# A change to a kernel

A Trainium2 kernel in Tile. Each change is traced through the code before it is run; then its result is given, and at the end why.

## The inputs

From the reference program:

~~~python
D_MODEL = 1024
BATCH = 1
SEQ = 512
DEPTH = 1
DEC_BATCH = 8
DEC_SEQ = 1
PAST_LEN = 4096
PAGE_SIZE = 128
D_MIX = D_MODEL
D_ATT = D_MIX // 2
D_SSM = D_MIX - D_ATT
HEAD_DIM = 64
ATT_HEADS = D_ATT // HEAD_DIM
SSM_GROUP = 16
SSM_GROUPS = D_SSM // SSM_GROUP
SSM_STATE = 64
Q_BLOCK = 128
EPS = 1e-6
FGATE_BIAS_MIN = 4.0
FGATE_BIAS_MAX = 12.0
POOL_NUM = 5
POOL_DEN = 4
D_IN_PROJ = 4 * D_ATT + ATT_HEADS + 2 * D_SSM
kernel_name = "fox_s5_parallel_hybrid_step"
~~~

The reference program's inputs, by name, type and shape:

~~~text
x_prompt: float32 [1, 512, 1024]
x_sample: float32 [8, 1, 1024]
c_prompt: float32 [1, 1024]
c_sample: float32 [8, 1024]
cache_k: float32 [1, 320, 128, 8, 64]
cache_v: float32 [1, 320, 128, 8, 64]
cache_logf: float32 [1, 320, 128, 8]
state_ssm_re: float32 [1, 8, 32, 64]
state_ssm_im: float32 [1, 8, 32, 64]
page_table: int32 [8, 32]
g_norm: float32 [1, 1024]
w_ada: float32 [1, 1024, 3072]
b_ada: float32 [1, 3072]
w_in: float32 [1, 1024, 3080]
b_fgate: float32 [1, 8]
a_re: float32 [1, 32, 64]
a_im: float32 [1, 32, 64]
log_dt: float32 [1, 32]
b_re: float32 [1, 32, 64, 16]
b_im: float32 [1, 32, 64, 16]
c_re: float32 [1, 32, 16, 64]
c_im: float32 [1, 32, 16, 64]
d_skip: float32 [1, 32, 16]
w_glu: float32 [1, 512, 512]
b_glu: float32 [1, 512]
w_out: float32 [1, 1024, 1024]
g_final: float32 [1024]
~~~

## The kernel

This version passes the check below. Parts that the changes do not touch are left out, as marked.

~~~python
import math
from contextlib import ExitStack, nullcontext
import numpy as np
import concourse.bass as bass
import concourse.tile as tile
from concourse import mybir
from concourse._compat import with_exitstack
from concourse.masks import make_identity
F32 = mybir.dt.float32
BF16 = mybir.dt.bfloat16
F32R = mybir.dt.float32r
I32 = mybir.dt.int32
AF = mybir.ActivationFunctionType
OP = mybir.AluOpType
AX = mybir.AxisListType
PSUM = bass.MemoryType.PSUM
D = 1024
S = 512
B = 8
H = 8
HD = 64
NG = 32
NS = 64
GC = 16
T = 8
# ... lines 26 to 30 left out
FILL0 = 0
SHIFT = 0
# ... lines 33 to 38 left out
HPK = 0
HP = 1
HPF = 0
HPS = 0
HPV = 0
XPOS = (2, 4)
PR = lambda b, c: 4 * (c % 2) if b < 2 and (b or c > 2) else 0
# ... lines 46 to 51 stand in the diff
EPS = 1e-6
WIN = 3080
NEG = -1e30
def dap(t, off, dims):
    return bass.AP(tensor=t.tensor, offset=t.offset + off, ap=[list(d) for d in dims])
@with_exitstack
def tile_fox_s5_step(ctx, tc, x_prompt, x_sample, c_prompt, c_sample, cache_k, cache_v, cache_logf,
                     st_re, st_im, page_table, g_norm, w_ada, b_ada, w_in, b_fgate, a_re, a_im,
                     log_dt, b_re, b_im, c_re, c_im, d_skip, w_glu, b_glu, w_out, g_final,
                     y_p, y_s, k_p, v_p, lf_p, hr_p, hi_p, k_s, v_s, lf_s, hr_s, hi_s):
    nc = tc.nc
    ctx.enter_context(tc.manual_schedule(engines={mybir.EngineType.Pool, mybir.EngineType.SP}))
    V, A, P, PE, SP = nc.vector, nc.scalar, nc.gpsimd, nc.tensor, nc.sync
# ... lines 65 to 72 stand in the diff
    sa = tc.tile_pool(name="early", bufs=1)
    early_pool, sa = sa, sa.__enter__()
    tb = tc.tile_pool(name="setup", bufs=1)
    setup_pool, tb = tb, tb.__enter__()
    ps = ctx.enter_context(tc.tile_pool(name="ps", bufs=1, space=PSUM))
    def mmt(name="mm"):
        return ps.tile([128, 512], F32, name="mm", bufs=2)
    def trt():
        return ps.tile([128, 512], F32, name="tr", bufs=1)
    def s2t():
        return ps.tile([128, 2, 512], F32, name="s2", bufs=1)
    tbn = [0]
    def tbt():
        tbn[0] += 1
        return ps.tile([128, 512], F32, name=("dq", "pv")[tbn[0] % 2], bufs=1)
    def smt():
        return ps.tile([128, 512], F32, name="sm", bufs=1)
    def mm(out, lhsT, rhs, start=True, stop=True, **k):
        PE.matmul(out, lhsT, rhs, start=start, stop=stop, **k)
    def acopy(out, in_, scale=None):
        if scale is None:
# ... lines 94 to 99 stand in the diff
        return tb.tile([128, n], F32, name=name)
    lam = tb.tile([128, 2, NG], F32, name="lam")
    dt = ttile("dt")
    lrd = ttile("lrd")
    th = tb.tile([128, 2, NG], F32, name="th")
    nn = tb.tile([128, 2, NG], F32, name="nn")
    am1 = ttile("am1")
    t1 = ttile("t1")
    t2 = ttile("t2")
# ... lines 109 to 116 left out
    SP.dma_start(vec[0:64], dap(c_sample, 0, [[128, 64], [1, 128]]))
    A.dma_start(an[:, 0], dap(a_re, 0, [[NS, NG], [0, 2], [1, NS]]))
    SP.dma_start(vec[64:72], dap(c_prompt, 0, [[128, 8], [1, 128]]))
    A.dma_start(an[:, 1], dap(a_im, 0, [[NS, NG], [0, 2], [1, NS]]))
    SP.dma_start(ldt, dap(log_dt, 0, [[0, 128], [1, NG]]))
    A.dma_start(vec[72:80], dap(g_norm, 0, [[128, 8], [1, 128]]))
    SP.dma_start(xs64, dap(x_sample, 0, [[128, 64], [1, 128]]))
    A.dma_start(vec[80:84], dap(b_glu, 0, [[128, 4], [1, 128]]))
    SP.dma_start(bad, dap(b_ada, 0, [[128, 16], [1, 128]]))
    wada, xnat = [], []
    def xload():
        t = kva.tile([128, 2, D], F32, name="kv")
        SP.dma_start(t, dap(x_prompt, 256 * len(xnat) * D, [[D, 128], [128 * D, 2], [1, D]]))
        xnat.append(t)
    for i in range(8):
        if i == 1:
            for j, src in enumerate((c_re, c_im)):
# ... lines 134 to 157 stand in the diff
    make_identity(nc, ident)
    pcol = sa.tile([128, 1], F32, name="pcol")
    P.iota(pcol, pattern=[[1, 1]], base=0, channel_multiplier=1, allow_small_or_imprecise_dtypes=True)
    ones = cp.tile([128, 128], F32, name="ones")
    V.memset(ones, 1.0)
    bns = []
    for i, src in enumerate((b_re, b_im)):
        bn = sa.tile([NG, NS, GC], F32, name=f"bn{i}")
        P.dma_start(bn, dap(src, 0, [[NS * GC, NG], [GC, NS], [1, GC]]))
        bns.append(bn)
    bfr = cp.tile([8, 8], F32, name="bfr")
    P.dma_start(bfr, dap(b_fgate, 0, [[0, 8], [1, 8]]))
    bfc = cp.tile([8, 1], F32, name="bfc")
    P.dma_start(bfc, dap(b_fgate, 0, [[1, 8], [1, 1]]))
    h0n = tb.tile([128, 2, 2, NS], F32, name="h0n")
    for i, src in enumerate((st_re, st_im)):
        for gh in range(2):
            P.dma_start(h0n[:, i, gh], dap(src, 16 * gh * NS, [[NG * NS, 8], [NS, 16], [1, NS]]))
    dkk = tb.tile([128, 2, 4, GC], F32, name="dkk")
    for q in range(4):
        P.dma_start(dkk[32 * q:32 * q + 32], dap(d_skip, 4 * GC * q, [[0, 32], [16 * GC, 2], [GC, 4], [1, GC]]))
    tri = tb.tile([128, 128], F32, name="tri")
    P.affine_select(tri, ones, pattern=[[-1, 128]], compare_op=OP.is_gt, fill=0.0, base=0, channel_multiplier=1)
    identb = cp.tile([128, 128], BF16, name="identb")
    V.tensor_copy(identb, ident)
    maskb = cp.tile([128, 128], BF16, name="maskb")
    P.memset(maskb, 0.0)
    P.affine_select(maskb, maskb, pattern=[[-1, 128]], compare_op=OP.is_ge, fill=NEG, base=0, channel_multiplier=1)
    nhalf = cp.tile([128, 8], F32, name="nhalf")
    V.memset(nhalf, -0.5)
    s4 = cp.tile([128, 32], F32, name="s4")
# ... lines 189 to 193 left out
    for hf in range(2):
        V.tensor_reduce(oh[:, hf, 4 * hf:4 * hf + 4], ident.rearrange("p (r q h) -> p q r h", r=4, q=4),
                        axis=AX.XY, op=OP.add)
# ... lines 197 to 200 left out
    cs = cp.tile([128, 8, 32], F32, name="cs")
# ... lines 202 to 229 left out
    t = smt()
    mm(t[:, :B + 1], pgsel, rhs)
    pg4 = sa.tile([128, B + 1], F32, name="pg4")
    V.tensor_scalar(pg4, t[:, :B + 1], 4.0, None, op0=OP.mult)
# ... lines 234 to 236 left out
    V.tensor_scalar(rowf, pg4[:, :B], pm, None, op0=OP.add)
    lidx = cp.tile([128, B], I32, name="lidx")
    V.tensor_copy(lidx, rowf)
    kidx = cp.tile([128, B, 8], I32, name="kidx")
    for c in range(8):
        V.tensor_scalar(kidx[:, :, c], rowf, 8.0, float(c), op0=OP.mult, op1=OP.add)
    krows = cache_k.rearrange("a n p h d -> (a n p h d)").rearrange("(r x) -> r x", x=2048)
    vrows = cache_v.rearrange("a n p h d -> (a n p h d)").rearrange("(r x) -> r x", x=2048)
    lrows = cache_logf.rearrange("a n p h -> (a n p h)").rearrange("(r x) -> r x", x=256)
    def gather(out, rows, idx):
        return P.indirect_dma_start(out=out, out_offset=None, in_=rows,
                                    in_offset=bass.IndirectOffsetOnAxis(ap=idx, axis=0))
    suf = cp.tile([128, B, 33, H], F32, name="suf")
    for b in range(B):
# ... lines 251 to 261 stand in the diff
    V.tensor_mul(xsT, xsT, rs[:, None, :].to_broadcast([128, 8, 8]))
    with hp():
        msb = sm.tile([128, 512], F32, name="e2")
        acopy(msb, t)
        t = trt()
        for i in range(4):
            PE.transpose(t[:, 128 * i:128 * i + 128], msb[:, 128 * i:128 * i + 128], ident)
        tv = t.rearrange("p (b n r) -> p n b r", b=4, n=4)
        Am = tb.tile([128, 8, 9], F32, name="Am")
        Bm = tb.tile([128, 8, 9], F32, name="Bm")
        bv = bcol.rearrange("p (n b) -> p n b", n=4)
        V.tensor_tensor(Bm.rearrange("p (n b) r -> p n b r", n=2), tv[:, 0:2, :, 0:9],
                        bv[:, 0:2, :, None].to_broadcast([128, 2, 4, 9]), op=OP.add)
        V.tensor_tensor(Am.rearrange("p (n b) r -> p n b r", n=2), tv[:, 2:4, :, 0:9],
                        bv[:, 2:4, :, None].to_broadcast([128, 2, 4, 9]), op=OP.add)
# ... lines 277 to 295 stand in the diff
    V.tensor_copy(s4r, s4[:64])
# ... lines 297 to 305 stand in the diff
    for i in range(2):
        PE.transpose(t[:, 32 * i:32 * i + 32], an[:, i].rearrange("g a p -> g (a p)"), ident[:NG, :NG])
    V.tensor_copy(lam, t[:, 0:64].rearrange("p (i g) -> p i g", i=2))
    A.activation(dt, ldt, AF.Exp)
    V.tensor_mul(lrd, lam[:, 0], dt)
    V.tensor_mul(th[:, 0], lam[:, 1], dt)
    V.tensor_scalar(th[:, 1], th[:, 0], 8.0, None, op0=OP.mult)
    mag = tb.tile([128, 2, NG], F32, name="mag")
    A.activation(mag[:, 0], lrd, AF.Exp)
    A.activation(mag[:, 1], lrd, AF.Exp, scale=8.0)
    MAGIC = 12582912.0
    V.tensor_scalar(nn, th, 1.0 / (2 * math.pi), MAGIC, op0=OP.mult, op1=OP.add)
    V.tensor_scalar(nn, nn, MAGIC, None, op0=OP.subtract)
# ... lines 319 to 321 left out
    for c in (C1, C2, C3):
        V.scalar_tensor_tensor(th, nn, -c, th, op0=OP.mult, op1=OP.add)
    V.tensor_scalar(th, th, -3.1415925, 3.1415925, op0=OP.max, op1=OP.min)
    sn_t = tb.tile([128, 2, 2, NG], F32, name="sn_t")
    V.scalar_tensor_tensor(nn, th, -1.0, th, op0=OP.mult, op1=OP.min)
    V.tensor_scalar(nn, nn, math.pi / 2, None, op0=OP.add)
    A.activation(sn_t[:, :, 1], th, AF.Sin)
    A.activation(sn_t[:, :, 0], nn, AF.Sin)
    pw = tb.tile([128, T + 1, 2, NG], F32, name="pw")
# ... lines 331 to 390 left out
    sgn = tb.tile([128, 3, T + 1, NG], F32, name="sgn")
    V.tensor_scalar(sgn[0:64, 0], pw[0:64, :, 1], -1.0, None, op0=OP.mult)
    V.tensor_copy(sgn[64:128, 0], pw[64:128, :, 1])
    V.tensor_copy(sgn[0:64, 1], pw[0:64, :, 0])
    V.tensor_scalar(sgn[64:128, 1], pw[64:128, :, 1], -1.0, None, op0=OP.mult)
    V.tensor_scalar(sgn[0:64, 2], pw[0:64, :, 1], -1.0, None, op0=OP.mult)
    V.tensor_scalar(sgn[64:128, 2], pw[64:128, :, 0], -1.0, None, op0=OP.mult)
    cT = tb.tile([128, 2, NG, GC], F32, name="cT")
    for i in range(2):
        t = tbt()
        for q in range(4):
            PE.transpose(t[:NS, 128 * q:128 * q + 128], cn[:, i, q], ident)
        for gh in range(2):
            acopy(cT[NS * gh:NS * gh + NS, i].rearrange("p g h -> p (g h)"), t[:NS])
    tV = tB
    tC = tb.tile([128, NG, GC], F32, name="tC")
    for l in range(T + 1):
        e, tt = (V, tV) if l % 3 == 2 else (P, tC)
        o = CA[:, :, l]
        e.tensor_tensor(o, cT[:, 0], sgn[:, 1, l, :, None].to_broadcast([128, NG, GC]), op=OP.mult)
        e.tensor_tensor(tt, cT[:, 1], sgn[:, 2, l, :, None].to_broadcast([128, NG, GC]), op=OP.mult)
# ... lines 412 to 418 stand in the diff
    for pb in range(4):
        xx = xnat[pb // 2][:, pb % 2]
        acopy(xx, xx, scale=rsx[:, pb:pb + 1])
    for k in range(8):
# ... lines 423 to 432 stand in the diff
            bp = tb.tile([128, 4, T, GC], F32, name="bp", bufs=2)
            bq = tb.tile([128, 4, T, GC], F32, name="bq")
            for o, x, y in ((bp, Bst, pw[:, 0:T, 0, gs]), (bq, Bsw, sgn[:, 0, 0:T, gs])):
                V.tensor_tensor(o, x[:, gs, None, :].to_broadcast([128, 4, T, GC]),
                                y.rearrange("p l g -> p g l")[:, :, :, None].to_broadcast([128, 4, T, GC]), op=OP.mult)
            V.tensor_add(bp, bp, bq)
            t = tbt()
            for i in range(4):
                PE.transpose(t[:, 128 * i:128 * i + 128], bp[:, i].rearrange("p l h -> p (l h)"), ident)
            acopy(BA[q][:, 4 * gh:4 * gh + 4].rearrange("p g x -> p (g x)"), t)
    DD = tp.tile([128, 2, 4, 2, GC], F32, name="DD")
    for a in range(2):
        V.tensor_tensor(DD[:, :, :, a], dkk, s4[:, None, None, 16 - 16 * a:32 - 16 * a].to_broadcast([128, 2, 4, GC]),
                        op=OP.mult)
# ... lines 447 to 449 left out
    for gh in range(2):
        rows = slice(64 * gh, 64 * gh + 64)
        gs = slice(16 * gh, 16 * gh + 16)
# ... lines 453 to 455 left out
    Wt = tp.tile([128, 2, 16, NCH], F32, name="slotW")
# ... lines 457 to 463 left out
    while n < NCH:
# ... lines 465 to 470 left out
        xr, xi = Wt[:, 0, :, 0:n], Wt[:, 1, :, 0:n]
# ... lines 472 to 485 left out
    for i in range(2):
        PE.transpose(t[:, 128 * i:128 * i + 128], h0n[:, i].rearrange("p a b -> p (a b)"), ident)
# ... lines 488 to 497 left out
    lf = cp.tile([128, 40], F32, name="lf")
    def forget_gates():
        xf = tb.tile([128, 40], F32, name="xf")
        V.memset(xf, 0.0)
        t = trt()
        for k in range(8):
# ... lines 504 to 512 stand in the diff
        mm(t[:8], s4[:, 0:8], e)
        flT = sm.tile([8, 512], F32, name="e2")
        A.activation(flT, t[:8], AF.Identity, bias=bfc)
        t = trt()
        for i in range(4):
            PE.transpose(t[:, 8 * i:8 * i + 8], flT[:, 128 * i:128 * i + 128], ident[:8, :8])
# ... lines 519 to 522 left out
        V.scalar_tensor_tensor(z1, xf, -1.0, xf, op0=OP.mult, op1=OP.max)
        A.activation(z1, z1, AF.Exp, scale=-1.0)
        V.tensor_scalar(z2, z1, 2.0, None, op0=OP.add)
# ... lines 526 to 528 left out
        V.tensor_scalar(z3, z2, 1.0 / 15.0, None, op0=OP.mult)
        for c in (13, 11, 9, 7, 5, 3):
            V.scalar_tensor_tensor(z3, z3, 1.0 / c, z2, op0=OP.add, op1=OP.mult)
        V.scalar_tensor_tensor(z3, z3, 1.0, z1, op0=OP.add, op1=OP.mult)
        V.tensor_scalar(xf, xf, 0.0, None, op0=OP.min)
        V.scalar_tensor_tensor(lf, z3, -2.0, xf, op0=OP.mult, op1=OP.add)
        SP.dma_start(dap(lf_p, 0, [[8, 128], [1024, 4], [1, 8]]), lf[:, 0:32].rearrange("p (q h) -> p q h", h=8))
        SP.dma_start(dap(lf_s, 0, [[8, 8], [1, 8]]), lf[0:8, 32:40])
        lfm = tb.tile([8, B, H], F32, name="lfm")
        V.tensor_mul(lfm, ident[:8, 0:8, None].to_broadcast([8, B, H]), lf[0:8, None, 32:40].to_broadcast([8, B, H]))
        t = smt()
        mm(t[:, 0:64], tri, suf[:, :, 0], start=True, stop=False)
        mm(t[:, 0:64], ones[:8], lfm.rearrange("p b h -> p (b h)"), start=False, stop=True)
        V.tensor_copy(bias, t[:, 0:64].rearrange("p (b h) -> p b h", h=8))
    def suffix():
        for s in range(30, -1, -1):
            P.tensor_tensor(suf[:, :, s], suf[:, :, s], suf[:, :, s + 1], op=OP.add)
    mT = cp.tile([8, 8], F32, name="mT")
    sn = cp.tile([8, 8], F32, name="sn")
    den = cp.tile([128, B, H], F32, name="den")
    pv_t = [None]
    kvp = [0, None]
    m8p = [None, None]
    def kvt():
        n = kvp[0]
        kvp[0] += 1
        return (kvp[1] if kvp[1] is not None and n % 5 in (3, 4) else kva).tile([128, 2048], F32, name="kv")
    o_last = [None]
    sc_t = {}
# ... lines 558 to 575 stand in the diff
        for gh in range(2):
            for g in range(16):
                PE.transpose(t[:16, 8 * (2 * g + gh):8 * (2 * g + gh) + 8],
                             u_s[:, 256 * gh + 16 * g:256 * gh + 16 * g + 16], ident[:8, :8])
        V.tensor_copy(U[0:16, :, :, NCH:], t[:16, 0:256].rearrange("p (g a r) -> p g a r", g=16, a=2))
        for g4 in range(4):
            t = trt()
            for i in range(4):
                PE.transpose(t[:, 128 * i:128 * i + 128], X[:, 4 * g4 + i].rearrange("p l h -> p (l h)"), ident)
            acopy(U[:, 4 * g4:4 * g4 + 4, :, 0:NCH], t.rearrange("p (g a c) -> p g a c", g=4, a=2))
        yield
        Hst = m8.tile([128, NG, NCH + 1], F32, name="m8")
        V.memset(Hst[:, :, 0], 0.0)
        hs = tp.tile([128, NG, 8], F32, name="hs")
        Toep = []
        def toep(q):
            tq = tp.tile([128, 8, 128], F32, name=f"slotB{q}")
            Toep.append(tq)
            for gh in range(2):
                t = trt()
                mm(t, identb[0:1], identb[0:1, 32:33].to_broadcast([1, 512]), start=True, stop=False, skip_group_check=True)
                for j in range(4):
                    g = 16 * gh + 4 * q + j
                    for r in range(4):
                        o = t[32 * r:32 * r + 32, 128 * j + 32 * (3 - r):128 * j + 128]
                        mm(o, Bzf[:, 32 * g:32 * g + 32], CA[:, g, 0:2 * r + 2], start=False, stop=False,
                           skip_group_check=True)
                        mm(o[:, 16:], Bzf[:, 32 * g + 16:32 * g + 48], CA[:, g, 0:2 * r + 1], start=False, stop=False,
                           skip_group_check=True)
                        mm(o[:, 0:32], ident[32 * q:32 * q + 32, 32 * q:32 * q + 32],
                           DD[32 * q:32 * q + 32, gh, j].rearrange("p a h -> p (a h)"), start=False, stop=True,
                           skip_group_check=True)
                acopy(tq[:, 4 * gh:4 * gh + 4].rearrange("p g x -> p (g x)"), t)
        for q in range(4):
# ... lines 610 to 622 left out
            wr, wi = Wt[:, 0, 4 * q:4 * q + 4], Wt[:, 1, 4 * q:4 * q + 4]
# ... lines 624 to 665 left out
        V.tensor_mul(y_sv, y_sv, u_s)
        V.tensor_add(y_sv, y_sv, t[:8])
        yield
        Gx = tp.tile([128, T, 16, GC], F32, name="slotW")
        for q in range(4):
            t = trt()
            for j in range(4):
                for gh in range(2):
                    g = 16 * gh + 4 * q + j
                    o = t[64 * gh:64 * gh + 64, 128 * j:128 * j + 128]
                    mm(o, U[:, 4 * q + j, gh, 0:NCH], Toep[q][:, 4 * gh + j], start=True, stop=False)
                    mm(o, Hst[:, g, 0:NCH], CA[:, g, 1:], start=False, stop=True)
            A.activation(Gx[:, :, 4 * q:4 * q + 4].rearrange("p t g h -> p g t h"),
                         t.rearrange("p (g t h) -> p g t h", g=4, t=T), AF.Gelu_apprx_tanh)
        yield
        gT = m8.tile([128, 4, S], F32, name="m8")
        for blk in range(2):
            for t4 in range(2):
                t = trt()
                for i in range(4):
                    PE.transpose(t[:, 128 * i:128 * i + 128], Gx[:, 4 * t4 + i, 8 * blk:8 * blk + 8].rearrange("p g h -> p (g h)"), ident)
                for gh in range(2):
                    V.tensor_copy(gT[:, 2 * gh + blk].rearrange("p (c t) -> p c t", t=T)[:, :, 4 * t4:4 * t4 + 4],
                                  t.rearrange("p (t a c) -> p a c t", t=4, a=2)[:, gh])
# ... lines 690 to 735 stand in the diff
        V.tensor_copy(selq, ident[:8, 0:8, None].to_broadcast([8, 8, 64]))
        cum = ap.tile([8, S], F32, name="cum")
        t = trt()
        for i in range(4):
            PE.transpose(t[:8, 128 * i:128 * i + 128], lf[:, 8 * i:8 * i + 8], ident)
        V.tensor_tensor_scan(cum, ones[:8, 0:1].to_broadcast([8, S]), t[:8], 0.0, op0=OP.mult, op1=OP.add)
        qk = []
        for j in range(2):
            x = ap.tile([66, 2, S], F32, name=f"qa{j}")
            V.memset(x[64:66], (-1.0, 1.0)[j])
            qk.append(x)
        for m in range(4):
# ... lines 748 to 791 stand in the diff
            PE.transpose(t[:8, 0:128], rd.rearrange("p a b -> p (a b)"), ident)
            rT = sm.tile([8, 128], F32, name="rT")
            V.tensor_copy(rT, t[:8, 0:128])
            t = trt()
            for qb in range(4):
                mm(t[:, 128 * qb:128 * qb + 128],
                   selq[:, 2 * qb:2 * qb + 2].rearrange("p a b -> p (a b)"), rT)
            rz = sm.tile([128, 512], F32, name="e2")
            acopy(rz, t)
            V.tensor_mul(attT[:, m], o, rz)
            yield
    seq = []
    for i in range(8 * B + 8 + LAG):
        if i < 8 * B:
            seq.append(("k", i // 8, i % 8))
        if i >= 8 + LAG:
            seq.append(("v", (i - 8 - LAG) // 8, (i - LAG) % 8))
# ... lines 809 to 882 left out
    def merge():
        t = smt()
        mm(t[:8, 0:64], ones[:, 0:8], den.rearrange("p b h -> p (b h)"))
        ds = sm.tile([8, 8, 8], F32, name="rT")
# ... lines 887 to 905 left out
        za_s, v_sv = res["za_s"], res["v_sv"]
# ... lines 907 to 913 left out
        ab = sm.tile([128, 64], F32, name="rT")
# ... lines 915 to 928 left out
    mTs = hTs
    def samp_out(k0):
        es = []
        t = s2t()
        for n in range(2):
            w = res["wo"][2 * n + k0 // 4]
            for k in range(4):
                mm(t[32 * k:32 * k + 32, n], mTs[:, k0 + k], w[:, k])
            e = sm.tile([128, 512], F32, name="e2")
            if n:
                V.tensor_copy(e, t[:, n])
            else:
                acopy(e, t[:, n])
            es.append(e)
        t = trt()
        for n in range(2):
            mm(t[32 * n:32 * n + 32], s4, es[n])
        o = sm.tile([64, 512], F32, name="e2")
        V.tensor_mul(o, t[:64], res["gsb"])
        V.tensor_add(res["xs2"], res["xs2"], o)
        return o
# ... lines 950 to 964 stand in the diff
            if kd == "k" and c == 0:
                if b == 0:
                    with tc.high_priority():
                        dec_q(b)
                else:
                    dec_q(b)
# ... lines 971 to 974 left out
                with tc.high_priority():
                    (dec_k if kd == "k" else dec_v)(n)
            else:
                (dec_k if kd == "k" else dec_v)(n)
            if kd == "k" and c == 7:
                with (tc.high_priority() if b < HPS else nullcontext()):
# ... lines 981 to 1026 stand in the diff
        ssT = rp.tile([128, 4, S], F32, name="ssT")
        for m in range(4):
            t = mmt()
            for k in range(4):
                mm(t, wgl[:, k, 128 * m:128 * m + 128], gT[:, k], start=(k == 0), stop=(k == 3))
            A.activation(ssT[:, m], t, AF.Sigmoid, bias=bgl[:, m:m + 1])
            V.tensor_mul(ssT[:, m], ssT[:, m], gT[:, m])
            yield
        mix_s = rp.tile([8, 2, 512], F32, name="mix_s")
        A.activation(y_sv, y_sv, AF.Gelu_apprx_tanh)
        t = trt()
        for k in range(4):
            PE.transpose(t[:, 8 * k:8 * k + 8], y_sv[:, 128 * k:128 * k + 128], ident[:8, :8])
        gTs = sm.tile([128, 4, 32], F32, name="e2")
        V.memset(gTs, 0.0)
        V.tensor_copy(gTs[:, :, 0:8], t[:, 0:32].rearrange("p (k r) -> p k r", r=8))
        t = mmt()
        for k in range(4):
            mm(t[32 * k:32 * k + 32], gTs[:, k], wgl[:, k])
        e = sm.tile([128, 512], F32, name="e2")
        acopy(e, t)
        bgr = sm.tile([8, 512], F32, name="e2")
        A.dma_start(bgr, dap(b_glu, 0, [[0, 8], [1, 512]]))
        t = mmt()
        mm(t[:8], s4[:, 0:8], e)
        V.tensor_add(mix_s[:, 1], t[:8], bgr)
        A.activation(mix_s[:, 1], mix_s[:, 1], AF.Sigmoid)
        V.tensor_mul(mix_s[:, 1], mix_s[:, 1], y_sv)
# ... lines 1055 to 1105 stand in the diff
        A.dma_start(gfB, dap(g_final, 0, [[0, 128], [1, D]]))
        mix = [(attT if k < 4 else ssT)[:, k % 4] for k in range(8)]
        wo = raw
        yield
        gateB = ap.tile([128, 2, 512], F32, name="gateB")
        for n in range(2):
            t = mmt()
            mm(t, ident[32 * n:32 * n + 32, 32 * n + 8:32 * n + 9].to_broadcast([32, 128]), gsb[32 * n:32 * n + 32])
# ... lines 1114 to 1120 stand in the diff
            yo = xr[:, pb]
            for n in range(2):
                t = mmt()
                for k in (4, 5, 6, 7, 0, 1, 2, 3):
                    mm(t, mix[k][:, 128 * pb:128 * pb + 128], wo[2 * n + k // 4][:, k % 4],
                       start=(k == 4), stop=(k == 3))
                z = sm.tile([128, 512], F32, name="e2")
# ... lines 1128 to 1130 left out
                if n == 0:
                    fs = sm.tile([128, 2], F32, name="fs", bufs=4)
                A.activation(z, yh, AF.Square, accum_out=fs[:, n:n + 1])
                yield
            fin.append((pb, yo, fs))
        while gd_left[0]:
            yield
        merge()
        for pb, yo, fs in fin:
            P.tensor_tensor(fs[:, 0:1], fs[:, 0:1], fs[:, 1:2], op=OP.add)
            rstd(fs[:, 0:1], fs[:, 0:1], 1)
            V.scalar_tensor_tensor(yo, yo, fs[:, 0:1], gfB, op0=OP.mult, op1=OP.mult)
            SP.dma_start(dap(y_p, 128 * pb * D, [[D, 128], [1, D]]), yo)
# ... lines 1144 to 1153 left out
    kvp[1] = ctx.enter_context(tc.tile_pool(name="kvb", bufs=2, reuse_waits="tile"))
    m8p[0] = ctx.enter_context(tc.tile_pool(name="m8", bufs=2, reuse_waits="tile"))
    late = ctx.enter_context(tc.tile_pool(name="late", bufs=1, reuse_waits="tile"))
    y_sv, u_s = (svec(n, late) for n in ("y_sv", "u_s"))
# ... lines 1158 to 1160 left out
    st_pool = tc.tile_pool(name="st", bufs=1, reuse_waits="tile")
    m8p[1] = st_pool.__enter__()
    for _ in range(PRE):
        next(gd)
    for _ in range(G1):
        next(gp)
    for _ in range(D1):
        next(gd)
    for _ in range(G2):
# ... lines 1170 to 1189 left out
    A.activation(o, xs2, AF.Square, accum_out=fs)
    fold = sm.tile([64, 64], F32, name="rT")
# ... lines 1192 to 1206 left out
def build(inputs):
# ... lines 1208 to 1210 left out
    for name in _INS:
        a = np.ascontiguousarray(inputs[name])
        arrays[f"in_{name}_dram"] = a
        args.append(nc.dram_tensor(f"in_{name}_dram", a.shape, mybir.dt.from_np(a.dtype), kind="ExternalInput").ap())
    for i, shape in enumerate(_OUTS):
        args.append(nc.dram_tensor(f"out_{i}_dram", shape, F32, kind="ExternalOutput").ap())
# ... lines 1217 to 1224 left out
~~~

## The check

Each version is built for the chip and then run in the instruction-level simulator with its race detector on. The run must end, and the outputs must be finite and agree with the reference within bounds. A version can fail by a data race, a semaphore race, a deadlock, NaN or inf, wrong values, a read of memory that it has not written, or a refusal by the build. The simulator fills memory that was never written with NaN and refuses most reads of bytes that still belong to an earlier tile. Tile gives a tile its slot at its first write; tiles of one tag take their slots in the order in which the code first writes them, while other ready work may be reordered; a deadlock over slots is found when the kernel is built.

## Change 1, to the kernel above

~~~diff
--- before.py
+++ after.py
@@ -46,6 +46,8 @@
 AR = lambda b, c: 0
 WEN = "VVVV"
 PZC = 4
+LOP = lambda sec, p: False
+LOH = lambda k: False
 NCH = S // T
 NPG = 32
 NPOOL = 320
@@ -65,8 +67,7 @@
     WE = [{"V": V, "P": P}[c] for c in WEN]
     cp = ctx.enter_context(tc.tile_pool(name="consts", bufs=1))
     sm = ctx.enter_context(tc.tile_pool(name="small", bufs=2))
-    wp = ctx.enter_context(tc.tile_pool(name="w", bufs=3))
-    qkp = ctx.enter_context(tc.tile_pool(name="qk", bufs=2))
+    wp = ctx.enter_context(tc.tile_pool(name="w", bufs=2))
     tp = tc.tile_pool(name="tab", bufs=1, side="right")
     tab_pool, tp = tp, tp.__enter__()
     kva = ctx.enter_context(tc.tile_pool(name="kva", bufs=3))
@@ -94,6 +95,10 @@
             A.activation(out, in_, AF.Copy)
         else:
             A.activation(out, in_, AF.Copy, scale=scale)
+    def mm3(out, l, r, start=True, stop=True):
+        mm(out, l[0], r[0], start=start, stop=False)
+        mm(out, l[0], r[1], start=False, stop=False)
+        mm(out, l[1], r[0], start=False, stop=stop)
     def hp():
         return tc.high_priority() if HP else nullcontext()
     def ttile(name, n=NG):
@@ -134,24 +139,36 @@
                 SP.dma_start(cn[:, j], dap(src, 0, [[NS, 128], [128 * NS, 4], [1, NS]]))
         if i in XPOS:
             xload()
-        t = wp.tile([128, 2 * D], F32, name="w")
-        SP.dma_start(t, dap(w_ada, 128 * i * 3 * D, [[3 * D, 128], [1, 2 * D]]))
+        if i % 3 == 2:
+            t = [wp.tile([128, D], F32, name="wr") for _ in range(2)]
+            for j in range(2):
+                SP.dma_start(t[j], dap(w_ada, 128 * i * 3 * D + j * D, [[3 * D, 128], [1, D]]))
+        else:
+            t = wp.tile([128, 2, D], F32, name="w")
+            SP.dma_start(t, dap(w_ada, 128 * i * 3 * D, [[3 * D, 128], [D, 2], [1, D]]))
+            t = [t[:, 0], t[:, 1]]
         wada.append(t)
     SEC = dict(q=0, k=512, v=1024, za=1536, u=2056, zs=2568)
-    W = {}
-    def wload(sec, h, pool=wp):
-        w = pool.tile([128, 8, 256], F32, name=("w", "qk")[pool is qkp])
-        SP.dma_start(w, dap(w_in, SEC[sec] + 256 * h, [[WIN, 128], [128 * WIN, 8], [1, 256]]))
-        W[sec, h] = w
+    W, WS = {}, {}
+    def wload(sec, p):
+        w = wp.tile([128, 8, 128], F32, name="wr")
+        SP.dma_start(w, dap(w_in, SEC[sec] + 128 * p, [[WIN, 128], [128 * WIN, 8], [1, 128]]))
+        W[sec, p] = w
+    def wsplit(sec, p):
+        w = W.pop((sec, p))
+        x = wp.tile([128, 2, 8, 128], F32R, name="w")
+        acopy(x[:, 0], w)
+        (P if LOP(sec, p) else V).tensor_tensor(x[:, 1], w, x[:, 0], op=OP.subtract)
+        return x
     wfl = tb.tile([128, 8, 32], F32, name="wfl")
     V.memset(wfl, 0.0)
     SP.dma_start(wfl[:, :, 0:8], dap(w_in, 2048, [[WIN, 128], [128 * WIN, 8], [1, 8]]))
-    for h in range(2):
-        wload("q", h)
+    for p in range(4):
+        wload("q", p)
     while len(xnat) < 2:
         xload()
-    for h in range(2):
-        wload("u", h, qkp)
+    for p in range(2):
+        wload("u", p)
     pt_i = sa.tile([NPG, B], I32, name="pt_i")
     P.dma_start(pt_i, dap(page_table, 0, [[1, NPG], [NPG, B]]))
     ident = cp.tile([128, 128], F32, name="ident")
@@ -251,11 +268,12 @@
         gather(suf[:, b, 0:32].rearrange("p s h -> p (s h)"), lrows, lidx[:, b:b + 1])
     P.memset(suf[:, :, 32], 0.0)
     bias = cp.tile([128, B, H], F32, name="bias")
-    hT = cp.tile([128, 8, S], F32, name="hT")
+    hh = cp.tile([128, 8, S], F32R, name="hh")
+    hl = cp.tile([128, 8, S], F32R, name="hl")
     t = mmt()
     for k in range(8):
         for n in range(4):
-            mm(t[32 * n:32 * n + 32], cs[:, k], wada[k][:, 512 * n:512 * n + 512],
+            mm(t[32 * n:32 * n + 32], cs[:, k], wada[k][n // 2][:, 512 * (n % 2):512 * (n % 2) + 512],
                start=(k == 0), stop=(k == 7))
     hTs = cp.tile([128, 8, 32], F32, name="hTs")
     V.memset(hTs, 0.0)
@@ -277,19 +295,15 @@
         V.scalar_tensor_tensor(Am, Am, 1.0, gcol[:, 0:8, None].to_broadcast([128, 8, 9]), op0=OP.add, op1=OP.mult)
         V.tensor_mul(xsT, xsT, Am[:, :, 0:8])
         V.tensor_add(hTs[:, :, 0:8], xsT, Bm[:, :, 0:8])
-    def sproj(sec, hs=(0, 1)):
-        t = mmt()
-        for h in hs:
-            for k in range(8):
-                q = k % 4
-                mm(t[32 * q:32 * q + 32, 256 * h:256 * h + 256], hTs[:, k], W[sec, h][:, k],
-                   start=(k < 4), stop=(k >= 4))
-        e = sm.tile([128, 512], F32, name="e2")
-        c = slice(256 * hs[0], 256 * hs[-1] + 256)
-        acopy(e[:, c], t[:, c])
-        t2 = mmt()
-        mm(t2[:8, c], s4[:, 0:8], e[:, c])
-        return t2[:8, c]
+    def sproj(sec, p):
+        t = smt()
+        for k in range(8):
+            q = k % 4
+            mm(t[32 * q:32 * q + 32, 0:128], hTs[:, k], W[sec, p][:, k], start=(k < 4), stop=(k >= 4))
+        e = sm.tile([128, 128], F32, name="e2")
+        acopy(e, t[:, 0:128])
+        mm(t[:8, 128:256], s4[:, 0:8], e)
+        return t[:8, 128:256]
     def svec(name, pool=None):
         return (pool or cp).tile([8, 512], F32, name=name)
     s4r = cp.tile([64, 32], F32R, name="s4r")
@@ -297,9 +311,11 @@
     qhl = cp.tile([64, 512], F32R, name="q_s")
     V.tensor_copy(qhl, ident[:64, 64:65].to_broadcast([64, 512]))
     with hp():
-        t = sproj("q")
-        acopy(qhl[0:8], t, scale=HD ** -0.5)
-        V.scalar_tensor_tensor(qhl[32:40], t, HD ** -0.5, qhl[0:8].bitcast(F32), op0=OP.mult, op1=OP.subtract)
+        for p in range(4):
+            t = sproj("q", p)
+            c = slice(128 * p, 128 * p + 128)
+            acopy(qhl[0:8, c], t, scale=HD ** -0.5)
+            V.scalar_tensor_tensor(qhl[32:40, c], t, HD ** -0.5, qhl[0:8, c].bitcast(F32), op0=OP.mult, op1=OP.subtract)
     BA = [tp.tile([128, 8, 128], F32, name=f"slotB{q}") for q in range(4)]
     CA = tp.tile([128, NG, T + 1, GC], F32, name="CA")
     t = tbt()
@@ -412,7 +428,7 @@
         e.tensor_tensor(o, o, tt, op=OP.add)
     ssx = tb.tile([128, 4], F32, name="ssx")
     for pb in range(4):
-        junk = hT[:, 2 * pb:2 * pb + 2].rearrange("p a x -> p (a x)")
+        junk = BA[pb].rearrange("p a x -> p (a x)")
         A.activation(junk, xnat[pb // 2][:, pb % 2], AF.Square, accum_out=ssx[:, pb:pb + 1])
     rsx = tb.tile([128, 4], F32, name="rsx")
     rstd(rsx, ssx, 4)
@@ -423,10 +439,13 @@
         t = (trt, smt)[k % 2]()
         for pb in range(4):
             PE.transpose(t[:, 128 * pb:128 * pb + 128], xnat[pb // 2][:, pb % 2, 128 * k:128 * k + 128], ident)
+        x = sm.tile([128, 512], F32, name="e2")
         if k % 2:
-            V.tensor_scalar(hT[:, k], t, Am[:, k, 8:9], Bm[:, k, 8:9], op0=OP.mult, op1=OP.add)
+            V.tensor_scalar(x, t, Am[:, k, 8:9], Bm[:, k, 8:9], op0=OP.mult, op1=OP.add)
         else:
-            A.activation(hT[:, k], t, AF.Identity, scale=Am[:, k, 8:9], bias=Bm[:, k, 8:9])
+            A.activation(x, t, AF.Identity, scale=Am[:, k, 8:9], bias=Bm[:, k, 8:9])
+        acopy(hh[:, k], x)
+        (P if LOH(k) else V).tensor_tensor(hl[:, k], x, hh[:, k], op=OP.subtract)
     for q in range(4):
         for gh in range(2):
             gs = slice(16 * gh + 4 * q, 16 * gh + 4 * q + 4)
@@ -504,9 +523,10 @@
             mm(t[:32, 0:8], hTs[:, k], wfl[:, k, 0:8], start=(k == 0), stop=(k == 7))
         V.tensor_add(xf[0:8, 32:40], t[0:8, 0:8], bfr)
         t = mmt()
-        for k in range(8):
-            q = k % 4
-            mm(t[32 * q:32 * q + 32], wfl[:, k], hT[:, k], start=(k < 4), stop=(k >= 4))
+        for i, x in enumerate((hh, hl)):
+            for k in range(8):
+                q = k % 4
+                mm(t[32 * q:32 * q + 32], wfl[:, k], x[:, k].bitcast(F32), start=(i == 0 and k < 4), stop=(i == 1 and k >= 4))
         e = sm.tile([128, 512], F32, name="e2")
         acopy(e, t)
         t = mmt()
@@ -558,18 +578,22 @@
     def ssm_phase():
         m8, st = m8p[0], m8p[1]
         X = m8.tile([128, 16, T, GC], F32, name="m8")
-        for t2 in range(T // 2):
+        for p in range(4):
+            gh, hf = p // 2, p % 2
+            acopy(u_s[:, 128 * p:128 * p + 128], sproj("u", p))
+            w = wsplit("u", p)
+            if p < 2:
+                wload("u", p + 2)
             t = mmt()
-            for i in range(2):
-                tau = 2 * t2 + i
+            for j in range(4):
                 for k in range(8):
-                    for gh in range(2):
-                        mm(t[64 * gh:64 * gh + 64, 256 * i:256 * i + 256], hT[:, k, tau:S:T],
-                           W["u", gh][:, k], start=(k == 0), stop=(k == 7))
-            for i in range(2):
-                acopy(X[:, :, T - 1 - (2 * t2 + i)], t[:, 256 * i:256 * i + 256].rearrange("p (g h) -> p g h", h=GC))
+                    mm3(t[:, 128 * j:128 * j + 128],
+                        [x[:, k].rearrange("p (c i a) -> p i a c", i=T // 2, a=2)[:, T // 2 - 1 - j] for x in (hh, hl)],
+                        [w[:, i, k] for i in range(2)], start=(k == 0), stop=(k == 7))
+            for par in range(2):
+                acopy(X[64 * gh:64 * gh + 64, 8 * hf:8 * hf + 8, 1 - par:T:2].rearrange("p g l h -> p l g h"),
+                      t[64 * par:64 * par + 64].rearrange("p (l g h) -> p l g h", l=4, h=GC))
             yield
-        acopy(u_s, sproj("u"))
         U = m8.tile([128, 16, 2, NCH + 8], F32, name="m8")
         V.memset(U[:, :, :, NCH:], 0.0)
         t = trt()
@@ -690,46 +714,29 @@
         res["gT"] = gT
         yield
     res = {}
-    def proj_v(v_sv):
-        vn = m8p[0].tile([128, 4, 512], F32, name="m8")
-        res["vn"] = vn
-        for h in range(2):
-            for p2 in range(2):
-                t = mmt()
-                for i in range(2):
-                    pb = 2 * p2 + i
-                    for k in range(8):
-                        mm(t[:, 256 * i:256 * i + 256], hT[:, k, 128 * pb:128 * pb + 128], W["v", h][:, k],
-                           start=(k == 0), stop=(k == 7))
-                acopy(vn[:, 2 * p2:2 * p2 + 2, 256 * h:256 * h + 256], t.rearrange("p (b x) -> p b x", b=2))
-                yield
-            acopy(v_sv[:, 256 * h:256 * h + 256], sproj("v", (h,)))
-        SP.dma_start(dap(v_p, 0, [[512, 128], [128 * 512, 4], [1, 512]]), vn)
-        res["vn"] = vn
-    def projT(sec, m):
+    def projT(sec, p):
+        w = wsplit(sec, p)
         t = mmt()
         for k in range(8):
-            mm(t, W[sec, m // 2][:, k, 128 * (m % 2):128 * (m % 2) + 128], hT[:, k], start=(k == 0), stop=(k == 7))
+            mm3(t, [w[:, i, k] for i in range(2)], [x[:, k] for x in (hh, hl)], start=(k == 0), stop=(k == 7))
         return t
-    def proj_qk():
-        res["qk"] = []
-        for j, sec in enumerate(("q", "k")):
-            x = qkp.tile([128, 4, S], F32, name="qk")
-            res["qk"].append(x)
-            for m in range(4):
-                acopy(x[:, m], projT(sec, m), scale=(HD ** -0.5, 1.0)[j])
-                if j == 0 and m % 2 == 1:
-                    wload("k", m // 2)
-                yield
-        sample_kv()
-        for h in range(2):
-            wload("v", h)
+    def proj_v(m, ap, v_sv):
+        acopy(v_sv[:, 128 * m:128 * m + 128], sproj("v", m))
+        w = wsplit("v", m)
+        vn = ap.tile([128, 4, 128], F32, name="vn", bufs=2)
+        t = mmt()
+        for pb in range(4):
+            for k in range(8):
+                mm3(t[:, 128 * pb:128 * pb + 128], [x[:, k, 128 * pb:128 * pb + 128] for x in (hh, hl)],
+                    [w[:, i, k] for i in range(2)], start=(k == 0), stop=(k == 7))
+        acopy(vn, t.rearrange("p (b x) -> p b x", b=4))
+        SP.dma_start(dap(v_p, 128 * m, [[512, 128], [128 * 512, 4], [1, 128]]), vn)
+        return vn
     def proj_gate(sec, m, dst):
         z = sm.tile([128, 512], F32, name="e2")
         A.activation(z, projT(sec, m), AF.Silu)
         V.tensor_mul(dst[:, m], dst[:, m], z)
     def attn(rp, ap):
-        vn = res["vn"]
         attT = res["attT"]
         dn = rp.tile([128, 4, H], F32, name="dn")
         selq = ap.tile([8, 8, 64], F32, name="selq")
@@ -748,44 +755,44 @@
             qa, ka = qk
             for j in range(2):
                 x = qk[j]
-                for hh in range(2):
-                    acopy(x[0:64, hh], res["qk"][j][64 * hh:64 * hh + 64, m])
+                for i in range(2):
+                    acopy(x[0:64, i], res["qk"][m][j][64 * i:64 * i + 64])
                 SP.dma_start(x[64 + j:65 + j], cum[2 * m:2 * m + 2])
             t = trt()
             for pb in range(4):
-                PE.transpose(t[:, 128 * pb:128 * pb + 128], res["qk"][1][:, m, 128 * pb:128 * pb + 128], ident)
+                PE.transpose(t[:, 128 * pb:128 * pb + 128], res["qk"][m][1][:, 128 * pb:128 * pb + 128], ident)
             kn = sm.tile([128, 512], F32, name="e2")
             acopy(kn, t)
             SP.dma_start(dap(k_p, 128 * m, [[512, 128], [128 * 512, 4], [1, 128]]),
                          kn.rearrange("p (b x) -> p b x", b=4))
             yield
-            PT = [ap.tile([128, 4, S], F32, name=f"PT{hh}") for hh in range(2)]
+            PT = [m8p[0].tile([128, 4, S], F32, name="m8"), ap.tile([128, 4, S], F32, name="PT1")]
             for qb in range(4):
                 n = 128 * (qb + 1)
                 t = s2t()
-                for hh in range(2):
-                    lhs = qa[:, hh, 128 * qb:128 * qb + 128]
+                for i in range(2):
+                    lhs = qa[:, i, 128 * qb:128 * qb + 128]
                     if qb:
-                        mm(t[:, hh, 0:128 * qb], lhs, ka[:, hh, 0:128 * qb])
-                    mm(t[:, hh, 128 * qb:n], identb, maskb, start=True, stop=False)
-                    mm(t[:, hh, 128 * qb:n], lhs, ka[:, hh, 128 * qb:n], start=False, stop=True)
+                        mm(t[:, i, 0:128 * qb], lhs, ka[:, i, 0:128 * qb])
+                    mm(t[:, i, 128 * qb:n], identb, maskb, start=True, stop=False)
+                    mm(t[:, i, 128 * qb:n], lhs, ka[:, i, 128 * qb:n], start=False, stop=True)
                 nm = sm.tile([128, 2], F32, name="nm")
                 V.tensor_reduce(nm, t[:, :, 0:n], axis=AX.X, op=OP.max, negate=True)
-                for hh in range(2):
+                for i in range(2):
                     pr = ap.tile([128, S], F32, name="pr", bufs=2)
-                    A.activation(pr[:, 0:n], t[:, hh, 0:n], AF.Exp, bias=nm[:, hh:hh + 1],
-                                 accum_out=dn[:, qb, 2 * m + hh:2 * m + hh + 1])
+                    A.activation(pr[:, 0:n], t[:, i, 0:n], AF.Exp, bias=nm[:, i:i + 1],
+                                 accum_out=dn[:, qb, 2 * m + i:2 * m + i + 1])
                     t2 = trt()
                     for kb in range(qb + 1):
                         PE.transpose(t2[:, 128 * kb:128 * kb + 128], pr[:, 128 * kb:128 * kb + 128], ident)
-                    acopy(PT[hh][:, 0:qb + 1, 128 * qb:128 * qb + 128],
+                    acopy(PT[i][:, 0:qb + 1, 128 * qb:128 * qb + 128],
                           t2[:, 0:n].rearrange("p (k x) -> p k x", x=128))
                 yield
             o = mmt()
             for kb in range(4):
-                for hh in range(2):
-                    mm(o[64 * hh:64 * hh + 64, 128 * kb:], vn[:, kb, 128 * m + 64 * hh:128 * m + 64 * hh + 64],
-                       PT[hh][:, kb, 128 * kb:], start=(kb == 0), stop=(kb == 3), skip_group_check=True)
+                for i in range(2):
+                    mm(o[64 * i:64 * i + 64, 128 * kb:], res["vn"][m][:, kb, 64 * i:64 * i + 64],
+                       PT[i][:, kb, 128 * kb:], start=(kb == 0), stop=(kb == 3), skip_group_check=True)
             rd = sm.tile([128, 4, 2], F32, name="rd")
             V.reciprocal(rd, dn[:, :, 2 * m:2 * m + 2])
             t = trt()
@@ -950,15 +957,24 @@
     def drain(g):
         for _ in g:
             pass
-    def sample_kv():
-        ks = sm.tile([8, 512], F32, name="e2")
-        acopy(ks, sproj("k"))
-        SP.dma_start(dap(k_s, 0, [[512, 8], [1, 512]]), ks)
-        qk = sm.tile([8, 512], F32, name="e2")
-        V.tensor_copy(qk, qhl[32:40].bitcast(F32))
-        V.tensor_add(qk, qk, qhl[0:8].bitcast(F32))
+    def proj_qk(m, ap):
+        x = [ap.tile([128, S], F32, name=n) for n in ("qp", "kp")]
+        for j, sec in enumerate(("q", "k")):
+            if j:
+                sample_k(m)
+            acopy(x[j], projT(sec, m), scale=(HD ** -0.5, 1.0)[j])
+            yield
+        res["qk"][m] = x
+    def sample_k(m):
+        c = slice(128 * m, 128 * m + 128)
+        ks = sm.tile([8, 128], F32, name="rT")
+        acopy(ks, sproj("k", m))
+        SP.dma_start(dap(k_s, 128 * m, [[512, 8], [1, 128]]), ks)
+        qk = sm.tile([8, 128], F32, name="rT")
+        V.tensor_copy(qk, qhl[32:40, c].bitcast(F32))
+        V.tensor_add(qk, qk, qhl[0:8, c].bitcast(F32))
         V.tensor_mul(qk, qk, ks)
-        V.tensor_reduce(sn, qk.rearrange("p (h d) -> p h d", d=64), axis=AX.X, op=OP.add)
+        V.tensor_reduce(sn[:, 2 * m:2 * m + 2], qk.rearrange("p (h d) -> p h d", d=64), axis=AX.X, op=OP.add)
     def decode():
         sent = 0
         for n, (kd, b, c) in enumerate(seq):
@@ -981,46 +997,23 @@
                     dec_soft(b)
             yield
     def prompt():
-        s5, fill = ssm_phase(), proj_qk()
+        s5 = ssm_phase()
         for _ in range(4):
             next(s5)
             yield
-        for i in range(SHIFT):
-            next(s5)
-            yield
-            next(fill)
-            yield
-        for _ in range(FILL0):
-            next(fill)
-            yield
+        for x in (("q", 0), ("k", 0)):
+            wload(*x)
         for _ in s5:
             yield
-            next(fill, None)
-            yield
-        yield from fill
         st_pool.__exit__(None, None, None)
         tab_pool.__exit__(None, None, None)
         rp = ctx.enter_context(tc.tile_pool(name="pers", bufs=1, side="right", reuse_waits="tile"))
         ap_pool = tc.tile_pool(name="att", bufs=1, side="right", reuse_waits="tile")
         ap = ap_pool.__enter__()
         v_sv, za_s = u_s, y_sv
-        yield from proj_v(v_sv)
-        SP.dma_start(dap(v_s, 0, [[512, 8], [1, 512]]), v_sv)
         gsb = rp.tile([64, 512], F32, name="gsb")
         for n in range(2):
             A.dma_start(gsb[32 * n:32 * n + 32], dap(b_ada, 2 * D + 512 * n, [[0, 32], [1, 512]]))
-        gw = []
-        def gate_load():
-            w = wp.tile([128, 2, D], F32, name="w")
-            SP.dma_start(w, dap(w_ada, 256 * len(gw) * 3 * D + 2 * D, [[3 * D, 128], [128 * 3 * D, 2], [1, D]]))
-            gw.append(w)
-        def gate_part(j):
-            gt = mmt()
-            for n in range(2):
-                for k in range(2):
-                    mm(gt[32 * n:32 * n + 32], cs[:, 2 * j + k], gw[j][:, k, 512 * n:512 * n + 512],
-                       start=(k == 0), stop=(k == 1))
-            V.tensor_add(gsb, gsb, gt[:64])
         wgl = wp.tile([128, 4, 512], F32, name="w")
         SP.dma_start(wgl, dap(w_glu, 0, [[512, 128], [128 * 512, 4], [1, 512]]))
         gT = res["gT"]
@@ -1055,51 +1048,75 @@
         yield
         attT = rp.tile([128, 4, S], F32, name="attT")
         res["attT"] = attT
+        res["qk"], res["vn"] = {}, {}
+        gw = []
+        def gate_load():
+            w = wp.tile([128, 2, D], F32, name="w")
+            SP.dma_start(w, dap(w_ada, 256 * len(gw) * 3 * D + 2 * D, [[3 * D, 128], [128 * 3 * D, 2], [1, D]]))
+            gw.append(w)
+        def gate_part(j):
+            gt = mmt()
+            for n in range(2):
+                for k in range(2):
+                    mm(gt[32 * n:32 * n + 32], cs[:, 2 * j + k], gw[j][:, k, 512 * n:512 * n + 512],
+                       start=(k == 0), stop=(k == 1))
+            V.tensor_add(gsb, gsb, gt[:64])
+        def zs(m):
+            c = slice(128 * m, 128 * m + 128)
+            z = sm.tile([8, 128], F32, name="rT")
+            A.activation(z, sproj("zs", m), AF.Silu)
+            V.tensor_mul(mix_s[:, 1, c], mix_s[:, 1, c], z)
+            proj_gate("zs", m, ssT)
+        def za(m):
+            A.activation(za_s[:, 128 * m:128 * m + 128], sproj("za", m), AF.Silu)
+            proj_gate("za", m, attT)
+        order = [("q", 0), ("k", 0), ("v", 0)]
+        for m in range(4):
+            order.append(("zs", m))
+            if m < 3:
+                order += [("q", m + 1), ("k", m + 1), ("v", m + 1)]
+            order.append(("za", m))
+        pos = [2]
+        def ahead():
+            if pos[0] < len(order):
+                wload(*order[pos[0]])
+            pos[0] += 1
+        def qkv(m):
+            for _ in proj_qk(m, ap):
+                ahead()
+                yield
+            res["vn"][m] = proj_v(m, ap, v_sv)
+            ahead()
+            yield
+        yield from qkv(0)
         at = attn(rp, ap)
         for m in range(4):
-            if m == 0:
-                wload("zs", 0)
-                wload("za", 0)
-                gate_load()
-            c = slice(256 * (m // 2), 256 * (m // 2) + 256)
+            nxt = qkv(m + 1) if m < 3 else iter(())
             for i in range(6):
                 next(at)
                 yield
+                if i == 0:
+                    gate_load()
+                    zs(m)
+                    ahead()
+                    yield
                 if i == 1:
-                    proj_gate("zs", m, ssT)
+                    gate_part(m)
+                if i in (1, 2, 3):
+                    next(nxt, None)
                     yield
-                if i == 3 and m % 2 == 1:
-                    z = sm.tile([8, 512], F32, name="e2")
-                    A.activation(z[:, c], sproj("zs", (m // 2,)), AF.Silu)
-                    V.tensor_mul(mix_s[:, 1, c], mix_s[:, 1, c], z[:, c])
-                    A.activation(za_s[:, c], sproj("za", (m // 2,)), AF.Silu)
-                    if m == 1:
-                        gate_load()
-                        gate_part(0)
-                        wload("zs", 1)
-                    yield
-                if i == 2 and m == 2:
-                    gate_part(1)
-                    gate_load()
-                    yield
-                if i == 2 and m == 3:
-                    gate_part(2)
-                    gate_load()
-                    yield
-            proj_gate("za", m, attT)
-            if m == 1:
-                wload("za", 1)
-            if m == 3:
-                gate_part(3)
+            za(m)
+            ahead()
             yield
         drain(at)
+        SP.dma_start(dap(v_s, 0, [[512, 8], [1, 512]]), v_sv)
         ap_pool.__exit__(None, None, None)
         ap = ctx.enter_context(tc.tile_pool(name="end", bufs=1, side="right", reuse_waits="tile"))
         wo = []
         raw = []
         for n in range(2):
             for kh in range(2):
-                w = (wp, qkp)[n].tile([128, 4, 512], F32, name=("w", "qk")[n])
+                w = (wp, m8p[0])[n].tile([128, 4, 512], F32, name=("w", "m8")[n])
                 SP.dma_start(w, dap(w_out, 512 * kh * D + 512 * n, [[D, 128], [128 * D, 4], [1, 512]]))
                 raw.append(w)
         gfB = ap.tile([128, D], F32, name="gfB")
@@ -1114,7 +1131,7 @@
             acopy(gateB[:, n], t)
         res.update(end=ap, wo=wo, gfB=gfB, mix_s=mix_s, v_sv=v_sv, za_s=za_s, gsb=gsb)
         yield
-        xr = hT.rearrange("p (b a) x -> p b (a x)", a=2)
+        xr = ap.tile([128, 4, D], F32, name="xr")
         SP.dma_start(xr, dap(x_prompt, 0, [[D, 128], [128 * D, 4], [1, D]]))
         fin = []
         for pb in range(4):
~~~

### Trace

1. Hunks in order.
 - Constants `LOP`, `LOH`: both select V.
 - Pools: `wp` goes from 3 to 2 bufs and gains a tag `wr`; `qkp` is gone.
 - `mm3` is new: three products into one PSUM range.
 - Setup loads: `wada[2]` and `wada[5]` become pairs of `wr` tiles, the rest `w` tiles viewed as halves; `wload` takes 128 columns; `wsplit` makes an F32R high/low pair in tag `w`.
 - `hT` becomes `hh` and `hl` (F32R), and the adaLN indexing changes.
 - `sproj` works on 128 columns in bank `sm`; `qhl` is filled in four parts.
 - `junk` moves to `BA[pb]`; the hT loop goes through an `e2` tile.
 - Forget gates sum over `hh` and `hl`.
 - `ssm_phase` fills `X` per column block.
 - `projT`, `proj_v`, `proj_qk` and `sample_k` work per m; `attn` takes per-m q, k, v, with `PT[0]` in tag `m8`.
 - `prompt` has a new load order; `wo` n=1 uses `m8`; `xr` is its own tile.

2. Space, per partition. Consts: `hT` 16 KiB becomes 32 KiB, +16. `wp`: 3×8 = 24 becomes 2×8 + 2×4 = 24. `qkp`: 2×8 = 16 removed. Left net 0. In `att`: `PT0` −8, `qp`+`kp` +4, `vn` 2×2 = +4, net 0. In `end`: `xr` +16, giving 24 printed with `gfB` and `gateB`. The `att` bytes it follows are selq 2, cum 2, qa0/qa1 8, PT1 8, pr 4, qp/kp 4, vn 4 = 32. The `m8` tag already has U at 9216 bytes, above the 8192 of PT or wo. No growth.

3. Setup slots. Tag `w`: i=0,1 take both slots, i=3,4 wait for adaLN k=0,1, i=6,7 for k=3,4. Tag `wr`: i=2 takes both, i=5 waits for k=2, q0 and q1 for k=5, q2 and q3 for the readers of q0 and q1, u0 and u1 for those of q2 and q3. SP runs in code order, so could q2's load block something that `sproj("q", 0)` needs? That needs `hTs`, hence `vec`, `bad`, `xs64` and all of `wada`; every SP load of these is earlier, and `XPOS` puts both `xload` calls inside the loop. `wfl` is also ahead. Nothing behind u1 feeds q0..q3. The chain closes without a cycle.

4. adaLN index: n=3 reads `wada[k][1][:, 512:1024]`, original columns 1536..2047. The DMA dims `[D, 2], [1, D]` give the same layout. Correct.

5. `sproj`. Quadrant q gets k=q (start) then k=q+4 in columns 0:128; `acopy(e, t[:, 0:128])` reads all four written quadrants. Then `mm(t[:8, 128:256], s4[:, 0:8], e)` starts a new group in the same bank. Does its start harm the first group? The Trainium skill's PSUM page says that start clears bits, not data, and the group is already finished and read, since `e` is an input. Closed. For q, `c` runs 0:128 to 384:512; `qhl[32:40, c]` reads `qhl[0:8, c]` just written.

6. F32R operands. `acopy(x[:, 0], w)` writes F32R on ScalarE; V then computes `w - x[:, 0]` into `x[:, 1]`, with an F32R input not bitcast. The earlier `qhl` line bitcasts such an input. Is the plain form refused? Element size is 4 bytes and the value is a float32; the Trainium skill's DMA page says a float32r source is read as float32, though that is about DMA. For VectorE the Trainium skill does not say, and a residual risk stays. In `mm3` both operands are F32R in every product: h·h, h·l, l·h. The forget gate instead pairs F32 `wfl` with `.bitcast(F32)`, so no mixed pair exists.

7. hT loop. `x` is written by V or A, `hh[:, k]` by `acopy`, `hl[:, k]` by V from both. All eight k are filled before any reader. `junk = BA[pb]` is 8×128 = 1024 elements, the size of `xnat[..][:, pb % 2]`; BA is fully rewritten per half later by `acopy(BA[q]...)`, ordered as accesses of one tile. Closed.

8. Forget gates: quadrant q takes k=q with hh (start), q+4 with hh, q and q+4 with hl (stop at the last). The sum is wfl·(hh+hl). Correct.

9. `X` filling. `"p (c i a) -> p i a c"` with c=64, i=4, a=2: tau = 2i+a. For j, i = 3−j, so the position T−1−tau is 2j+1−a. The store uses `1 - par:T:2`, index j at 1−par+2j: match, for j=0 (tau 6,7 at 1,0) and j=3 (tau 0,1 at 7,6). PSUM rows are 64a+c; par takes rows 64·par. Columns are 8 groups of 16 for block p, so groups 16gh+8hf onward: match. The `lhsT` is [128, 2, 64], a two-level free pattern of 128 columns with steps 1 and 8; multi-level moving operands are already used (`CA[:, g, 0:2 * r + 2]`), but no printed stationary one is. Partition stays in dim 0 as the SBUF page demands; a small builder risk remains.

10. PSUM accumulation for `mm3` in one bank: j=0's 24 matmuls complete before j=1's start, so the cleared bits belong to a finished group. The same holds for `proj_v`'s pb loop.

11. u loads: u2 after `wsplit("u", 0)`, u3 after u1's. q0 and k0 are loaded after p=3 and wait for u2 and u3, both already split. `u_s` is written in four blocks before the transposes read it.

12. Load order against use. Start: q0, k0 held, `pos`=2. q0 used, v0 loaded; k0 used, zs0 loaded; v0 used, q1 loaded. m=0: zs0 used, k1 loaded; i=1 q1 used, v1; i=2 k1 used, za0; i=3 v1 used, zs1; end: za0 used, q2. m=1: zs1 used, k2; the pattern repeats. In m=2, v3 used brings zs3, za2 used brings za3; m=3 ends with `order` exhausted. At most two `wr` tiles are ever awaited, and first use equals load order. Each `sproj` precedes the `W.pop` of its block.

13. Tag `w` late: `wgl` is read to the end of the sample gate, before `qkv(0)`. In each m, `gate_load` then zs's split take slots, and `gate_part(m)` at i=1 frees the gate tile before q's split needs anything. `raw` n=0 takes two slots after za3. No cycle.

14. `qp`, `kp` with one buf: attn's first step of m reads both fully (`acopy`, transposes); `qkv(m+1)` starts at i=1. `vn` with two bufs: m+1 is written at i=3, m read at i=5. attn yields 1+4+1 = 6 per m, matching `range(6)`. `PT[0]` follows gT in `m8`; U and Hst are dead by then, and columns read per kb (128·kb onward) are those written for qb ≥ kb.

15. `v_sv` is `u_s`: last read as u in `V.tensor_mul(y_sv, y_sv, u_s)`, earlier than `proj_v`. `za_s` is `y_sv`: last read in the `mix_s` product, earlier than `za(0)`. The `v_s` store moves after `drain(at)`, when four blocks exist. `sn` columns 2m:2m+2 are filled by m=2's i=2 at the latest; its reader is in left-out lines, with `merge` called after the end.

16. Names: `hh` as a loop variable is renamed in `attn`; `xr` and `wo` are rebuilt. Any use of removed names in left-out lines cannot be seen.

17. Weighing: no slot cycle, stale read or index error appears. The riskiest new access is the strided F32R stationary view of step 9; the store `1 - par:T:2` closes its values, and only builder acceptance of F32R inputs to V and of that view is open. Forecast: passes.

Verdict before the run: it passes the check (chance of passing: 75 in 100).

### Result

The version was refused by the build.

~~~text
AssertionError: matmul: the stationary operand (lhsT) lowers to [[4096, 128], [1, 2], [8, 64]], which must be a [K, M] pattern with exactly one free dimension (got 3 dims including the partition dim); slice or rearrange lhsT so its free dims merge (the compiler back end: "RHS AP can only have one free dimension")
  line 1002, in prompt: next(s5)
  line 590, in ssm_phase: mm3(t[:, 128 * j:128 * j + 128],
  line 99, in mm3: mm(out, l[0], r[0], start=start, stop=False)
  line 92, in mm: PE.matmul(out, lhsT, rhs, start=start, stop=stop, **k)
~~~

## Trying a fix

Step 9 named this view but left its acceptance as a small risk. The message prints the stationary operand as [[4096, 128], [1, 2], [8, 64]]: 128 partitions with a row of 8 × 512 = 4096 elements, then `a` with step 1 and count 2, then `c` with step T = 8 and count 64. These two free dims cannot merge, because 2 × 1 is not 8. The new rearranged list in `ssm_phase` causes it. A repair needs one free dim per `lhsT`: `x[:, k, tau:S:T]`, 64 columns, as before the change. Each parity gets its own PSUM tile, so every F32R product writes from partition 0 and needs no column tile at 64. The other printed `mm3` calls have contiguous stationary slices.

~~~diff
--- before.py
+++ after.py
@@ -585,13 +585,13 @@
             if p < 2:
                 wload("u", p + 2)
-            t = mmt()
-            for j in range(4):
-                for k in range(8):
-                    mm3(t[:, 128 * j:128 * j + 128],
-                        [x[:, k].rearrange("p (c i a) -> p i a c", i=T // 2, a=2)[:, T // 2 - 1 - j] for x in (hh, hl)],
-                        [w[:, i, k] for i in range(2)], start=(k == 0), stop=(k == 7))
             for par in range(2):
+                t = mmt()
+                for j in range(4):
+                    tau = T - 2 - 2 * j + par
+                    for k in range(8):
+                        mm3(t[0:64, 128 * j:128 * j + 128], [x[:, k, tau:S:T] for x in (hh, hl)],
+                            [w[:, i, k] for i in range(2)], start=(k == 0), stop=(k == 7))
                 acopy(X[64 * gh:64 * gh + 64, 8 * hf:8 * hf + 8, 1 - par:T:2].rearrange("p g l h -> p l g h"),
-                      t[64 * par:64 * par + 64].rearrange("p (l g h) -> p l g h", l=4, h=GC))
+                      t[0:64].rearrange("p (l g h) -> p l g h", l=4, h=GC))
             yield
         U = m8.tile([128, 16, 2, NCH + 8], F32, name="m8")
~~~

Each stationary view now has one free dim, step 8 and count 64. With tau = 6 − 2j + par, the target index 7 − tau is 2j + 1 − par, which the store already uses. Two `mm` tiles per block fit the tag's two bufs, each copied before its slot returns, and SBUF use does not change. What remains is a second fault that the refusal hid in later code, such as slot order or space in the attention phase, so passing is likely but not certain. Chance of passing: 70 in 100.

The patched version passed the check.

The passing run confirms that the 64-column views cure the fault for the check, and that nothing later fails it; the patched version was not run on a chip. It gives up the 128-column stationary operand: 192 products per block instead of 96. The reason "because 2 × 1 is not 8" tests the dims in the wrong nesting: `a` is the outer one, and its step 1 would have to equal 8 × 64 = 512. They do not merge either way.

## Why change 1 failed

The rule is the message's: lhsT must be a [K, M] pattern with exactly one free dimension after lowering. Here the two free dimensions would merge only if the outer step equalled the inner step times its count. Before the change, `hT[:, k, tau:S:T]` fixed one token offset per product and sent the two halves to different output rows, so a single stepped slice was enough and there was nothing to merge.

On a chip. The build refuses this version, so no program exists and nothing reaches a chip.

The trace in hindsight. Step 9 reached the right line and described the operand correctly as "a two-level free pattern of 128 columns with steps 1 and 8", but left it as "a small builder risk". It noted that no printed stationary operand had such a pattern and did not draw the consequence. Its example was also wrong: `CA[:, g, 0:2 * r + 2]` is no two-level precedent. With `g` fixed, the `l` and `h` dimensions of `CA` are contiguous and merge into one, and that operand is the moving one besides. Setting the removed line `hT[:, k, tau:S:T]` beside the new view, and trying to merge the latter's two dimensions, would have shown how the new operand differed.

Step 17 rightly said that the builder's acceptance of the view was open; its false step was to forecast a pass with that question unanswered. The other worry, an F32R input to VectorE without a bitcast in step 6, does not explain this refusal; the patched version keeps that line in `wsplit` and passes.

To carry over. When a change rearranges a matmul's lhsT, write out its [step, count] pairs and check that the free dimensions merge into one; an operand whose dimensions are contiguous is no precedent for one whose are not.
